# A change to a kernel

A Trainium2 kernel in Tile for eight cores. Each change is traced through the code before it is run; then its result is given, and at the end why.

## The inputs

From the reference program:

~~~python
D_MODEL = 1024
BATCH = 1
SEQ = 1024
DEPTH = 1
N_HEADS = 8
HEAD_DIM = 64
V_DIM = 2 * HEAD_DIM
ATTN_QK = N_HEADS * 2 * HEAD_DIM
ATTN_V = N_HEADS * V_DIM
Q_BLOCK = 128
POOL_WINDOWS = (2, 4, 8, 16)
N_POOL_GROUPS = len(POOL_WINDOWS)
POOL_GROUP_IN = 128
POOL_IN = N_POOL_GROUPS * POOL_GROUP_IN
POOL_GROUP_OUT = D_MODEL // N_POOL_GROUPS
N_BRANCHES = 2
IN_COLS = 2 * ATTN_QK + ATTN_V + POOL_IN + N_BRANCHES * D_MODEL
D_FF = -(-8 * D_MODEL // (3 * 256)) * 256
ALPHA = (2 * DEPTH) ** 0.25
BETA = (8 * DEPTH) ** -0.25
LN_EPS = 1e-5
RMS_EPS = 1e-5
N_MOD = 6
kernel_name = "hybrid_diffattn_multipool_deepnorm_block"
_first_inputs = setup_float32
_drawn_inputs = setup_float32
def setup_float32(seed: int = 0) -> dict:
    key = jax.random.key(0)
    ks = jax.random.split(key, 20)
    n = jax.random.normal
    f32 = jnp.float32
    L, D = DEPTH, D_MODEL
    return {
        "x": n(ks[0], (BATCH, SEQ, D), f32),
        "c": n(ks[1], (BATCH, D), f32),
        "w_ada": n(ks[2], (L, D, N_MOD * D), f32) * (0.5 * D ** -0.5),
        "b_ada": n(ks[3], (L, N_MOD * D), f32) * 0.01,
        "w_in": n(ks[4], (L, D, IN_COLS), f32) * D ** -0.5,
        "lambda_q1": n(ks[5], (L, HEAD_DIM), f32) * 0.1,
        "lambda_k1": n(ks[6], (L, HEAD_DIM), f32) * 0.1,
        "lambda_q2": n(ks[7], (L, HEAD_DIM), f32) * 0.1,
        "lambda_k2": n(ks[8], (L, HEAD_DIM), f32) * 0.1,
        "sub_g": 1.0 + 0.02 * n(ks[9], (L, V_DIM), f32),
        "w_pool": n(ks[10], (L, N_POOL_GROUPS, POOL_GROUP_IN, POOL_GROUP_OUT), f32) * POOL_GROUP_IN ** -0.5,
        "pool_scale": 1.0 + 0.1 * n(ks[11], (L, D), f32),
        "w_out": n(ks[12], (L, D, D), f32) * (BETA * D ** -0.5),
        "ln1_g": 1.0 + 0.02 * n(ks[13], (L, D), f32),
        "ln1_b": 0.02 * n(ks[14], (L, D), f32),
        "w_ffn_in": n(ks[15], (L, D, 2 * D_FF), f32) * D ** -0.5,
        "w_ffn_out": n(ks[16], (L, D_FF, D), f32) * (BETA * D_FF ** -0.5),
        "ln2_g": 1.0 + 0.02 * n(ks[17], (L, D), f32),
        "ln2_b": 0.02 * n(ks[18], (L, D), f32),
    }
def setup_float32(seed=0):
    import zlib
    import numpy as np
    out = dict(_first_inputs(seed))
    spreads = {}
    factors = {'b_ada': 8.0,
     'lambda_q1': 200.0,
     'lambda_k1': 8.0,
     'lambda_q2': 8.0,
     'lambda_k2': 8.0,
     'sub_g': 46.866,
     'pool_scale': 24.286,
     'ln1_g': 21.752,
     'ln1_b': 21.79,
     'ln2_g': 24.916,
     'ln2_b': 24.381,
     'w_ffn_in': 4.001,
     'w_ffn_out': 3.888}
    for name, (base, spread) in spreads.items():
        noise = np.random.default_rng([zlib.crc32(name.encode()), seed]).standard_normal(out[name].shape)
        drawn = base * np.exp(spread * noise) if base else spread * noise
        out[name] = __import__('jax').numpy.asarray(drawn.astype(out[name].dtype))
    for name, factor in factors.items():
        out[name] = (out[name] * factor).astype(out[name].dtype)
    return out
def setup_float32(seed=0):
    import zlib
    import numpy as np
    out = dict(_drawn_inputs(seed))
    spreads = {}
    factors = {'sub_g': 2.883, 'ln1_b': 2.696, 'ln2_g': 2.98, 'ln2_b': 2.963}
    for name, (base, spread) in spreads.items():
        noise = np.random.default_rng([zlib.crc32(name.encode()), seed]).standard_normal(out[name].shape)
        drawn = base * np.exp(spread * noise) if base else spread * noise
        out[name] = __import__('jax').numpy.asarray(drawn.astype(out[name].dtype))
    for name, factor in factors.items():
        out[name] = (out[name] * factor).astype(out[name].dtype)
    return out
def setup_inputs():
    return {k: jnp.asarray(v).astype(jnp.bfloat16) for k, v in setup_float32(0).items()}
~~~

## The kernel

This version passes the check below. Lines that stand in the diff are not repeated here, as marked.

~~~python
import numpy as np
import ml_dtypes
import concourse.bass as bass
import concourse.tile as tile
from concourse import mybir
F32 = mybir.dt.float32
BF = mybir.dt.bfloat16
AF = mybir.ActivationFunctionType
OP = mybir.AluOpType
AX = mybir.AxisListType
ALPHA = 2.0 ** 0.25
GROUPS = [list(range(8))]
DFF = 2816
def input_shard_spec():
    all8 = ("core_a", "core_b", "hbm")
    return {
        "c": (None, all8),
        "w_ada": (None, all8, None),
        "w_pool": (None, ("core_a", "core_b"), None, "hbm"),
        "pool_scale": (None, all8),
    }
def _tables():
    bf = ml_dtypes.bfloat16
    ident = np.eye(128, dtype=np.float32).astype(bf)
    qaug = np.zeros((8, 24, 1024), np.float32)
# ... lines 26 to 32 stand in the diff
        sl = 2.0 ** (-(c + 1))
        for i in range(8):
            cols = slice(128 * i, 128 * (i + 1))
            qaug[c, 3 * i, cols] = sl * loc
            qaug[c, 3 * i + 1, cols] = 1.0
            qaug[c, 3 * i + 2, cols] = 1.0
            for j in range(8):
                sg = float(np.sign(i - j))
                kc = slice(128 * j, 128 * (j + 1))
                kaug[c, 3 * i, kc] = -sg
                kaug[c, 3 * i + 1, kc] = -sl * 128 * abs(i - j)
                kaug[c, 3 * i + 2, kc] = sl * sg * loc
        diag[c] = -sl * np.abs(loc[:, None] - loc[None, :])
        half = (2, 4, 8, 16)[c // 2] // 2
        lo = np.clip(t - half, 0, 1024)
        hi = np.clip(t + half, 0, 1024)
# ... lines 49 to 70 stand in the diff
    KB = 1024
    from contextlib import ExitStack
    es = ExitStack()
    with es:
        P = es.enter_context(tc.tile_pool(name="P", bufs=1))
        big = es.enter_context(tc.tile_pool(name="big", bufs=2, space=bass.MemoryType.PSUM))
        sm = es.enter_context(tc.tile_pool(name="sm", bufs=4, space=bass.MemoryType.PSUM))
        D = es.enter_context(tc.tile_pool(name="D", bufs=1, space=bass.MemoryType.DRAM))
        es.enter_context(tc.manual_schedule(engines={E_.PE, E_.DVE, E_.Activation, E_.SP, E_.Pool}))
        def pbig():
            return big.tile([128, 1024], F32, name="pb", tag="pb")
        def psm(shape, dt=F32):
            return sm.tile(shape, dt, name="ps", tag="ps")
        blocks = [list(range(a, min(a + 4, 22))) for a in range(0, 22, 4)]
        w1 = [[P.tile([128, 8, 128 * len(b)], BF, name=f"w1_{j}_{g}") for g in range(2)] for j, b in enumerate(blocks)]
        ident = P.tile([128, 128], BF, name="ident")
        xo = P.tile([128, 1024], BF, name="xo")
        modc = P.tile([128, 48], F32, name="modc")
        g1b = P.tile([128, 1024], F32, name="g1b")
        rows = {n: P.tile([128, 1024], BF, name="row_" + n) for n in ("ln1_g", "ln1_b")}
        rv = P.tile([128, 8, 128], BF, name="rv")
        mhalf = P.tile([128, 8], F32, name="mhalf")
        moddr = D.tile([48, 128], F32, name="moddr")
        M_cm = tc.tile_pool(name="M", bufs=1)
        M = M_cm.__enter__()
        E_cm = tc.tile_pool(name="E", bufs=1, side="right")
        E = E_cm.__enter__()
        wada = E.tile([128, 6144], BF, name="wada", offset=0)
        hT = E.tile([128, 8, 1024], BF, name="hT", offset=16 * KB)
        win = [E.tile([128, 8, 128], BF, name=f"win{n}", offset=(32 + 2 * n) * KB) for n in range(3)]
        wug = E.tile([128, 8, 384], BF, name="wug", offset=38 * KB)
        xt = [E.tile([128, 1024], BF, name=f"x{t}", offset=(44 + 2 * t) * KB) for t in range(8)]
        xown = E.tile([128, 1024], BF, name="xown", offset=12 * KB)
        wo = E.tile([128, 8, 1024], BF, name="wo", offset=44 * KB)
        cc = M.tile([128, 1], BF, name="cc")
        bad = M.tile([48, 128], BF, name="bad")
        identf = M.tile([128, 128], F32, name="identf")
        qA = M.tile([128, 1024], BF, name="qA")
        qB = M.tile([128, 1024], BF, name="qB")
        kA = M.tile([128, 1024], BF, name="kA")
# ... lines 111 to 117 stand in the diff
        wps = M.tile([128, 128], BF, name="wps")
        psc = M.tile([128, 128], BF, name="psc")
        gsrc = M.tile([128, 18], F32, name="gsrc")
        gall = M.tile([128, 8, 18], F32, name="gall")
        gsrc2 = M.tile([128, 32], F32, name="gsrc2")
        gall2 = M.tile([128, 8, 32], F32, name="gall2")
        wadav = ins["w_ada"][0]
        S.dma_start(out=cc[:], in_=ins["c"][0].rearrange("(p o) -> p o", o=1))
        for h in range(2):
            SY.dma_start(out=wada[:, h * 1024:(h + 1) * 1024], in_=wadav[:, h * 1024:(h + 1) * 1024])
        pid = SY.partition_id()
# ... lines 129 to 145 stand in the diff
        S.activation(dum[:], gsrc[:, 0:1], AF.Tanh)
        dum2 = M.tile([128, 1], F32, name="dum2")
# ... lines 148 to 156 stand in the diff
        V.tensor_copy(cf[:], cc[:])
        S.activation(ct[:], cf[:], AF.Tanh, scale=0.5)
        V.scalar_tensor_tensor(ct[:], ct[:], 1.0, cf[:], OP.add, OP.mult)
        V.tensor_scalar(ca[:], ct[:], 0.5, None, OP.mult)
        pm = psm([128, 16])
        for j in range(16):
            T.matmul(pm[:, j:j + 1], wada[:, j * 128:(j + 1) * 128], ca[:], start=True, stop=True)
        st0 = M.tile([128, 2, 6], F32, name="st0")
# ... lines 165 to 174 stand in the diff
        T.transpose(pb_[:], bad[:], ident[0:48, 0:48])
        badT = M.tile([128, 48], F32, name="badT")
# ... lines 177 to 182 stand in the diff
        SY.dma_start(out=qA[64:88, :], in_=pidrow(d_qaug))
        SY.dma_start(out=qB[0:24, :], in_=pidrow(d_qaug))
        load_win(2)
        for h in range(2):
            SY.dma_start(out=wada[:, 2048 + h * 2048:4096 + h * 2048], in_=wadav[:, 2048 + h * 2048:4096 + h * 2048])
        SY.dma_start(out=diag[:], in_=pidrow(d_diag))
# ... lines 189 to 200 stand in the diff
            SY.dma_start(out=xo[16 * i:16 * i + 16, :], in_=xv[i, ds(pid, 1), :, :].rearrange("o b d -> (o b) d"))
        wov = ins["w_out"][0].rearrange("(k p) n -> p k n", p=128)
        for k in range(0, 8, 2):
            SY.dma_start(out=wo[:, k:k + 2, :], in_=wov[:, k:k + 2, :])
        for n in rows:
            SY.dma_start(out=rows[n][:], in_=ins[n][0].partition_broadcast(128))
        w1v = ins["w_ffn_in"][0].rearrange("(k p) c -> p k c", p=128)
        def load_w1(j):
            a = blocks[j][0] * 128
            n = len(blocks[j]) * 128
            for g in range(2):
                for k in range(0, 8, 4):
# ... lines 213 to 222 stand in the diff
                for j in range(4):
                    T.transpose(pt[:, j * 128:(j + 1) * 128], xt[4 * h + j][:, k * 128:(k + 1) * 128], ident[:])
                dst = hT[:, k, h * 512:(h + 1) * 512]
                if k % 2 == 1:
                    S.activation(dst, pt[:], AF.Identity, bias=modc[:, k:k + 1], scale=modc[:, 8 + k:9 + k])
                else:
                    V.tensor_scalar(dst, pt[:], modc[:, 8 + k:9 + k], modc[:, k:k + 1], OP.mult, OP.add)
        def qk(n, h):
            a, b, sc = ((qA, qB, 0.125), (kA, kB, 1.0))[n]
            pq = psm([128, 512])
            for k in range(8):
                T.matmul(pq[:], win[n][:, k, :], hT[:, k, h * 512:(h + 1) * 512], start=(k == 0), stop=(k == 7))
            hs = slice(h * 512, (h + 1) * 512)
            S.activation(a[0:64, hs], pq[0:64, :], AF.Copy, scale=sc)
            V.tensor_scalar(b[64:128, hs], pq[64:128, :], sc, None, OP.mult)
        for t in range(4):
            norm(t)
        trans(0)
# ... lines 241 to 248 stand in the diff
        th = M.tile([128, 8, 256], BF, name="th")
        sgA = M.tile([128, 8, 128], BF, name="sgA")
        pgt = M.tile([128, 8, 128], BF, name="pgt")
        pTs = M.tile([128, 8, 128], BF, name="pTs")
        def vproj(h):
            pv = psm([128, 4, 128])
            for j in range(4):
                t = 4 * h + j
                for k in range(8):
                    T.matmul(pv[:, j, :], hT[:, k, t * 128:(t + 1) * 128], win[2][:, k, :], start=(k == 0), stop=(k == 7))
            if h == 0:
                S.activation(vv[:, 0:4, :], pv[:], AF.Copy)
            else:
                V.tensor_copy(vv[:, 4:8, :], pv[:])
        lp = M.tile([128, 2, 64], F32, name="lp")
        ls = M.tile([128, 2], F32, name="ls")
        nlam = M.tile([128, 1], F32, name="nlam")
        subh = M.tile([128, 128], BF, name="subh")
        def small_prep():
            V.tensor_tensor(lp[:, 0, :], lamv[:, 0, :], lamv[:, 1, :], OP.mult)
            V.tensor_tensor(lp[:, 1, :], lamv[:, 2, :], lamv[:, 3, :], OP.mult)
            V.tensor_reduce(ls[:], lp[:], AX.X, OP.add)
            S.activation(ls[:], ls[:], AF.Exp)
            V.tensor_tensor(nlam[:], ls[:, 1:2], ls[:, 0:1], OP.subtract)
            V.tensor_scalar(nlam[:], nlam[:], -0.2, None, OP.add)
            V.tensor_scalar(subh[:], subg[:], 0.4, None, OP.mult)
            V.tensor_tensor(wps[:], wp[:], psc[:], OP.mult)
        def mod_rest():
            pm2 = psm([128, 32])
            for j in range(32):
                T.matmul(pm2[:, j:j + 1], wada[:, (16 + j) * 128:(17 + j) * 128], ca[:], start=True, stop=True)
# ... lines 280 to 286 stand in the diff
            pr_ = psm([48, 128])
            T.matmul(pr_[:], modc[:], identf[:], start=True, stop=True)
            mrow = M.tile([48, 128], F32, name="mrow")
# ... lines 290 to 300 stand in the diff
        st = {}
        def qkmm(i, m):
            q_, k_ = ((qA, kA), (qB, kB))[m]
            qs = slice(i * 128, (i + 1) * 128)
            ps = pbig()
            for h in range(2):
                isd = (i // 4 == h)
                T.matmul(ps[:, h * 512:(h + 1) * 512], q_[:, qs], k_[:, h * 512:(h + 1) * 512], start=True, stop=not isd)
                if isd:
                    T.matmul(ps[:, qs], ident[:], diag[:], start=False, stop=True)
            st[i, "ps", m] = ps
        def smax(i, m):
            if m == 0:
                st[i, "nm"] = A.tile([128, 2], F32, name="nm", bufs=3)
                st[i, "sm"] = A.tile([128, 2], F32, name="sums", bufs=3)
            V.tensor_reduce(st[i, "nm"][:, m:m + 1], st[i, "ps", m][:], AX.X, OP.max, negate=True)
        def sexp(i, m):
            pe = A.tile([128, 1024], BF, name=f"p{m}")
            S.activation(pe[:], st[i, "ps", m][:], AF.Exp, bias=st[i, "nm"][:, m:m + 1], accum_out=st[i, "sm"][:, m:m + 1])
            st[i, "p", m] = pe
        def ugp(i):
            pu = psm([128, 384])
            for k in range(8):
                T.matmul(pu[:], hT[:, k, i * 128:(i + 1) * 128], wug[:, k, :], start=(k == 0), stop=(k == 7))
            st[i, "pu"] = pu
        def ugp_evac(i):
# ... lines 327 to 334 stand in the diff
            cf_ = A.tile([128, 1], F32, name="cf_")
            V.reciprocal(rr[:], s_[:, 1:2])
# ... lines 337 to 344 stand in the diff
        def atrans(i):
            pa = psm([128, 8, 128], BF)
            for j in range(8):
                T.transpose(pa[:, j, :], st[i, "p", 0][:, j * 128:(j + 1) * 128], ident[:])
            st[i, "pa"] = pa
            st[i, "aT"] = (A.tile([128, 4, 128], BF, name="aT0"), A.tile([128, 4, 128], BF, name="aT1"))
        def acopyA(i):
            S.activation(st[i, "aT"][1][:], st[i, "pa"][:, 4:8, :], AF.Copy)
        def acopyV(i):
            V.tensor_copy(st[i, "aT"][0][:], st[i, "pa"][:, 0:4, :])
        def av(i):
            po = psm([128, 128])
# ... lines 357 to 362 stand in the diff
            G.tensor_scalar(ss[:], ss[:], st[i, "es"][:], None, OP.add)
            G.tensor_tensor(ss[:], ss[:], mhalf[:, 0:1], OP.pow)
            st[i, "ss"] = ss
        def pool1(i):
            srcs = []
            if i > 0:
                srcs.append((i - 1, 0))
            srcs.append((i, 1 if i == 0 else (3 if i == 7 else 2)))
            if i < 7:
                srcs.append((i + 1, 4))
# ... lines 373 to 433 stand in the diff
        w2 = [E.tile([128, 1024], BF, name=f"w2_{b}", offset=2 * b * KB) for b in range(22)]
        w2v = ins["w_ffn_out"][0].rearrange("(k p) n -> p k n", p=128)
        for j, blk in enumerate(blocks):
            for b in blk:
# ... lines 438 to 493 stand in the diff
            blk = blocks[j]
            n = len(blk) * 128
            pgq = psm([128, 512])
# ... lines 497 to 505 stand in the diff
            V.scalar_tensor_tensor(tht[:, 0:n], tht[:, 0:n], 1.0, pgq[:, 0:n], OP.add, OP.mult)
            V.tensor_tensor(act[:, 0:n], tht[:, 0:n], puq[:, 0:n], OP.mult)
            acts[j] = act
        def ffn2(j, hh):
            for h in hh:
                hs = slice(h * 512, (h + 1) * 512)
                for bi, b in enumerate(blocks[j]):
                    T.matmul(py2[:, hs], acts[j][:, bi * 128:(bi + 1) * 128], w2[b][:, hs], start=(b == 0), stop=(b == 21))
        for j in range(len(blocks)):
            ffn1(j)
# ... lines 516 to 532 stand in the diff
            inc = cg.remote_dma_broadcast_einops(gath[:], ob[:], remote_sem=rg, repeat="R p f -> S p R f")
            cg.wait_inc(rg, inc, acquire=[gath[:]])
        ov = out[0].rearrange("(i s b) d -> i b s d", i=8, s=8)
        for i in range(8):
            (SY if i % 2 == 0 else S).dma_start(out=ov[i], in_=gath[16 * i:16 * i + 16, :, :])
        E_cm.__exit__(None, None, None)
~~~

## The check

Each version is built for the chip and then run in the instruction-level simulator with its race detector on. The run must end, and the outputs must be finite and agree with the reference within bounds. A version can fail by a data race, a semaphore race, a deadlock, NaN or inf, wrong values, a read of memory that it has not written, or a refusal by the build. The simulator fills memory that was never written with NaN and refuses most reads of bytes that still belong to an earlier tile. Tile gives a tile its slot at its first write; tiles of one tag take their slots in the order in which the code first writes them, while other ready work may be reordered; a deadlock over slots is found when the kernel is built. The race detector takes semaphore waits and drains, with what follows from them, as order. Queue order serves between TensorE's matmuls and transposes, except in the row-tile case below; on another engine it does not order a compute instruction's write after an earlier compute instruction's read, whatever the distance. It also counts as data races, when nothing orders them, two engines on one PSUM bank and 32-partition quadrant, reads included; two matmuls from different row tiles of one tiling mode into one bank and quadrant; and two Pool instructions in which different Q7 cores both read or both write the same 16 partitions, the cores being counted from each operand's start partition. A wait on an engine's compute instruction covers its earlier compute instructions. Most reads of SBUF or PSUM bytes last written under another tensor's name are refused, padding included.

## Change 1, to the kernel above

~~~diff
--- before.py
+++ after.py
@@ -26,7 +26,6 @@
     kaug = np.zeros((8, 24, 1024), np.float32)
     diag = np.zeros((8, 128, 128), np.float32)
     band = np.zeros((8, 128, 5 * 128), np.float32)
-    invc = np.zeros((8, 128, 8), np.float32)
     loc = np.arange(128)
     t = np.arange(1024)
     for c in range(8):
@@ -49,22 +48,21 @@
         cnt = (hi - lo).astype(np.float32)
         full = ((t[:, None] >= lo[None, :]) & (t[:, None] < hi[None, :])).astype(np.float32)
         full -= np.diag(cnt)
+        full *= 0.5 / cnt[None, :]
         for b, (j, i) in enumerate([(0, 1), (0, 0), (1, 1), (7, 7), (2, 1)]):
             band[c, :, b * 128:(b + 1) * 128] = full[j * 128:(j + 1) * 128, i * 128:(i + 1) * 128]
-        invc[c] = (1.0 / cnt).reshape(8, 128).T
-    return ident, qaug.astype(bf), kaug.astype(bf), diag.astype(bf), band.astype(bf), invc
+    return ident, qaug.astype(bf), kaug.astype(bf), diag.astype(bf), band.astype(bf)
 def kernel(tc, ins, outs):
     nc = tc.nc
     V, S, T, G, SY = nc.vector, nc.scalar, nc.tensor, nc.gpsimd, nc.sync
     ds = bass.ds
-    ident_np, qaug_np, kaug_np, diag_np, band_np, invc_np = _tables()
+    ident_np, qaug_np, kaug_np, diag_np, band_np = _tables()
     d_ident = nc.inline_tensor(ident_np, name="c_ident")
     d_identf = nc.inline_tensor(np.eye(128, dtype=np.float32), name="c_identf")
     d_qaug = nc.inline_tensor(qaug_np, name="c_qaug")
     d_kaug = nc.inline_tensor(kaug_np, name="c_kaug")
     d_diag = nc.inline_tensor(diag_np, name="c_diag")
     d_band = nc.inline_tensor(band_np, name="c_band")
-    d_invc = nc.inline_tensor(0.5 * invc_np, name="c_invc")
     out = outs[0]
     x = ins["x"][0]
     E_ = mybir.EngineType
@@ -111,7 +109,6 @@
         kB = M.tile([128, 1024], BF, name="kB")
         diag = M.tile([128, 128], BF, name="diag")
         band = M.tile([128, 640], BF, name="band")
-        invc = M.tile([128, 8], F32, name="invc")
         lamv = M.tile([128, 4, 64], BF, name="lamv")
         subg = M.tile([128, 128], BF, name="subg")
         wp = M.tile([128, 128], BF, name="wp")
@@ -129,17 +126,15 @@
         SY.dma_start(out=xown[:], in_=x[ds(pid * 128, 128), :])
         S.dma_start(out=ident[:], in_=d_ident[:, :])
         S.dma_start(out=bad[:], in_=ins["b_ada"][0].rearrange("(j p) -> j p", p=128))
-        for t in range(8):
+        for t in range(4):
             SY.dma_start(out=xt[t][:], in_=x[t * 128:(t + 1) * 128, :])
         win_v = ins["w_in"][0].rearrange("(k p) c -> p k c", p=128)
         offs = [pid * 128, pid * 128 + 1024, pid * 128 + 2048, (pid // 2) * 128 + 3072, pid * 128 + 3584, pid * 128 + 4608]
         def load_win(n):
             dst = win[n][:] if n < 3 else wug[:, :, (n - 3) * 128:(n - 2) * 128]
-            SY.dma_start(out=dst, in_=win_v[:, :, ds(offs[n], 128)])
+            return SY.dma_start(out=dst, in_=win_v[:, :, ds(offs[n], 128)])
         def pidrow(src):
             return src[ds(pid, 1), :, :].rearrange("o r c -> (o r) c")
-        load_win(1)
-        load_win(0)
         G.memset(mhalf[:], -0.5)
         V.memset(gsrc[:], 1.0)
         dum = M.tile([128, 1], F32, name="dum")
@@ -148,9 +143,12 @@
         G.tensor_tensor(dum2[:], gsrc[:, 0:1], mhalf[:, 0:1], OP.pow)
         for z in (kA, kB, qA, qB):
             V.memset(z[:], 0.0)
-        def rsqrt(o, i, n=1):
-            G.tensor_scalar(o, i, 1e-5, None, OP.add)
-            G.tensor_tensor(o, o, mhalf[:, 0:n], OP.pow)
+        def rsqrt(o, i, eps=1e-5):
+            G.tensor_scalar(o, i, eps, None, OP.add)
+            G.tensor_tensor(o, o, mhalf[:, 0:1], OP.pow)
+        def after(inst, dep):
+            tc.add_manual_dep(inst.ins, dep.ins.name, mybir.DependencyInfo(
+                mybir.DependencyClass.Sync, mybir.DependencyReason.DATA), reason="keep the DMA queue clear")
         cf = M.tile([128, 1], F32, name="cf")
         ct = M.tile([128, 1], F32, name="ct")
         ca = M.tile([128, 1], BF, name="ca")
@@ -165,10 +163,11 @@
         for h in range(2):
             V.bn_stats(st0[:, h, :], xown[:, h * 512:(h + 1) * 512])
         V.bn_aggr(gsrc[:, 16:18], st0[:].rearrange("p a b -> p (a b)"))
-        V.tensor_copy(gsrc[:, 0:16], pm[:])
-        colm_cm = tc.collective(replica_groups=GROUPS, shared_outs=[gall[:], gall2[:]], sems=2)
+        rsqrt(gsrc[:, 17:18], gsrc[:, 17:18])
+        gate = V.tensor_copy(gsrc[:, 0:16], pm[:])
+        colm_cm = tc.collective(replica_groups=GROUPS, shared_outs=[gall[:], gall2[:], rv[:]], sems=3)
         colm = colm_cm.__enter__()
-        rs1, rs2 = colm.sems
+        rs1, rs2, rs = colm.sems
         inc1 = colm.remote_dma_broadcast_einops(gall[:], gsrc[:], remote_sem=rs1, repeat="R p f -> S p R f")
         colm.wait_inc(rs1, inc1, acquire=[gall[:]])
         pb_ = psm([128, 48], BF)
@@ -177,6 +176,15 @@
         V.tensor_copy(badT[:], pb_[:])
         for n in (1, 4):
             V.tensor_scalar(badT[:, 8 * n:8 * n + 8], badT[:, 8 * n:8 * n + 8], 1.0, None, OP.add)
+        after(load_win(1), gate)
+        for t in range(4, 8):
+            SY.dma_start(out=xt[t][:], in_=x[t * 128:(t + 1) * 128, :])
+        load_win(0)
+        for n, k in enumerate(("lambda_q1", "lambda_k1", "lambda_q2", "lambda_k2")):
+            SY.dma_start(out=lamv[:, n, :], in_=ins[k][0].partition_broadcast(128))
+        SY.dma_start(out=subg[:], in_=ins["sub_g"][0].partition_broadcast(128))
+        SY.dma_start(out=psc[:], in_=ins["pool_scale"][0].partition_broadcast(128))
+        SY.dma_start(out=wp[:], in_=ins["w_pool"][0].rearrange("o c e -> (o c) e"))
         for a, b in ((kA, kB), ):
             SY.dma_start(out=a[64:88, :], in_=pidrow(d_kaug))
             SY.dma_start(out=b[0:24, :], in_=pidrow(d_kaug))
@@ -189,12 +197,6 @@
         for n in range(3, 6):
             load_win(n)
         SY.dma_start(out=band[:], in_=pidrow(d_band))
-        SY.dma_start(out=invc[:], in_=pidrow(d_invc))
-        for n, k in enumerate(("lambda_q1", "lambda_k1", "lambda_q2", "lambda_k2")):
-            SY.dma_start(out=lamv[:, n, :], in_=ins[k][0].partition_broadcast(128))
-        SY.dma_start(out=subg[:], in_=ins["sub_g"][0].partition_broadcast(128))
-        SY.dma_start(out=psc[:], in_=ins["pool_scale"][0].partition_broadcast(128))
-        SY.dma_start(out=wp[:], in_=ins["w_pool"][0].rearrange("o c e -> (o c) e"))
         SY.dma_start(out=identf[:], in_=d_identf[:, :])
         xv = x.rearrange("(i s b) d -> i s b d", i=8, s=8)
         for i in range(8):
@@ -213,10 +215,8 @@
                     SY.dma_start(out=w1[j][g][:, k:k + 4, :], in_=w1v[:, k:k + 4, g * DFF + a:g * DFF + a + n])
         V.tensor_reduce(modc[:, 0:16], gall[:, :, 0:16].rearrange("p r j -> p j r"), AX.X, OP.add)
         V.tensor_tensor(modc[:, 0:16], modc[:, 0:16], badT[:, 0:16], OP.add)
-        rsx = M.tile([128, 8], F32, name="rsx")
-        rsqrt(rsx[:], gall[:, :, 17:18].rearrange("p r o -> p (r o)"), 8)
         def norm(t):
-            V.tensor_scalar(xt[t][:], xt[t][:], gall[:, t, 16:17], rsx[:, t:t + 1], OP.subtract, OP.mult)
+            V.tensor_scalar(xt[t][:], xt[t][:], gall[:, t, 16:17], gall[:, t, 17:18], OP.subtract, OP.mult)
         def trans(h):
             for k in range(8):
                 pt = psm([128, 512], BF)
@@ -241,8 +241,8 @@
         for t in range(4, 8):
             norm(t)
         qk(1, 0)
+        qk(0, 0)
         trans(1)
-        qk(0, 0)
         qk(1, 1)
         vv = M.tile([128, 8, 128], BF, name="vv")
         uu = M.tile([128, 8, 128], BF, name="uu")
@@ -280,7 +280,6 @@
             S.activation(gsrc2[:], pm2[:], AF.Copy)
             inc2 = colm.remote_dma_broadcast_einops(gall2[:], gsrc2[:], remote_sem=rs2, repeat="R p f -> S p R f")
             colm.wait_inc(rs2, inc2, acquire=[gall2[:]])
-            colm_cm.__exit__(None, None, None)
         def mod_rows():
             V.tensor_reduce(modc[:, 16:48], gall2[:].rearrange("p r j -> p j r"), AX.X, OP.add)
             V.tensor_tensor(modc[:, 16:48], modc[:, 16:48], badT[:, 16:48], OP.add)
@@ -290,11 +289,9 @@
             V.tensor_copy(mrow[:], pr_[:])
             SY.dma_start(out=moddr[:], in_=mrow[:])
             SY.dma_start(out=g1b[:], in_=modf[2048:3072].partition_broadcast(128))
+        def scale_g1():
+            G.tensor_scalar(g1b[:], g1b[:], 1.0 / ALPHA, None, OP.mult)
         modf = moddr[:].rearrange("r f -> (r f)")
-        vproj(0)
-        vproj(1)
-        mod_rest()
-        col = None
         A_cm = tc.tile_pool(name="A", bufs=2)
         A = A_cm.__enter__()
         RC = 128.0 ** -0.5
@@ -327,8 +324,8 @@
             pu = st[i, "pu"]
             S.activation(uu[:, i, :], pu[:, 0:128], AF.Copy)
             S.activation(th[:, i, :], pu[:, 128:384], AF.Tanh, scale=0.5)
-            G.tensor_scalar(th[:, i, :], th[:, i, :], 1.0, None, OP.add)
             G.tensor_tensor(sgA[:, i, :], th[:, i, 0:128], subh[:], OP.mult)
+            G.tensor_tensor(sgA[:, i, :], sgA[:, i, :], subh[:], OP.add)
         def comb(i):
             s_ = st[i, "sm"]
             rr = A.tile([128, 1], F32, name="rr")
@@ -337,8 +334,7 @@
             V.tensor_scalar(cf_[:], s_[:, 0:1], rr[:], nlam[:], OP.mult, OP.mult)
             p0, p1 = st[i, "p", 0], st[i, "p", 1]
             V.tensor_scalar(p1[:], p1[:], cf_[:], None, OP.mult)
-            G.tensor_tensor(p0[:, 768:1024], p0[:, 768:1024], p1[:, 768:1024], OP.add)
-            V.tensor_tensor(p0[:, 0:768], p0[:, 0:768], p1[:, 0:768], OP.add)
+            V.tensor_tensor(p0[:], p0[:], p1[:], OP.add)
             es_ = A.tile([128, 1], F32, name="es_")
             G.tensor_scalar(es_[:], s_[:, 0:1], s_[:, 0:1], 1e-5, OP.mult, OP.mult)
             st[i, "es"] = es_
@@ -357,6 +353,8 @@
             for j in range(8):
                 T.matmul(po[:], st[i, "aT"][j // 4][:, j % 4, :], vv[:, j, :], start=(j == 0), stop=(j == 7))
             st[i, "po"] = po
+        def rms(i):
+            po = st[i, "po"]
             sq = A.tile([128, 128], F32, name="sq")
             ss = A.tile([128, 1], F32, name="ss")
             S.activation(sq[:], po[:], AF.Square, scale=RC, accum_out=ss[:])
@@ -373,61 +371,83 @@
             pp = psm([128, 128])
             for n, (j, b) in enumerate(srcs):
                 T.matmul(pp[:], uu[:, j, :], band[:, b * 128:(b + 1) * 128], start=(n == 0), stop=(n == len(srcs) - 1))
-            S.activation(pTs[:, i, :], pp[:], AF.Copy)
+            st[i, "pp"] = pp
+        def pool1e(i):
+            S.activation(pTs[:, i, :], st[i, "pp"][:], AF.Copy)
         def pool2(i):
             p2 = psm([128, 128])
             T.matmul(p2[:], pTs[:, i, :], wps[:], start=True, stop=True)
-            V.scalar_tensor_tensor(pgt[:, i, :], p2[:], invc[:, i:i + 1], th[:, i, 128:256], OP.mult, OP.mult)
+            V.scalar_tensor_tensor(pgt[:, i, :], th[:, i, 128:256], 1.0, p2[:], OP.add, OP.mult)
         tot = [0]
         def mix(i):
             mx = A.tile([128, 128], BF, name="mx")
             mxb = A.tile([128, 128], BF, name="mxb")
             V.scalar_tensor_tensor(mx[:], st[i, "po"][:], st[i, "ss"][:], sgA[:, i, :], OP.mult, OP.mult)
             V.tensor_tensor(mxb[:], mx[:], pgt[:, i, :], OP.add)
-            tot[0] += cx.remote_dma_broadcast_einops(
+            tot[0] += colm.remote_dma_broadcast_einops(
                 rv[16 * i:16 * i + 16, :, :], mxb[:], remote_sem=rs, rearrange="R (S b) c -> S b R c")
-        cx_cm = tc.collective(replica_groups=GROUPS, shared_outs=[rv[:]], sems=1)
-        cx = cx_cm.__enter__()
-        (rs,) = cx.sems
         for i in range(10):
-            if i < 8:
+            new, c1, c2 = i < 8, 1 <= i < 9, 2 <= i
+            if new:
                 qkmm(i, 0)
                 smax(i, 0)
                 sexp(i, 0)
-            if 2 <= i:
+            if i == 0:
+                qkmm(i, 1)
+                smax(i, 1)
+                small_prep()
+                vproj(0)
+                vproj(1)
+            if c2:
+                av(i - 2)
+            if new:
+                ugp(i)
+                ugp_evac(i)
+            if c2:
+                rms(i - 2)
                 pool2(i - 2)
             if i == 0:
+                sexp(i, 1)
                 qk(0, 1)
-                small_prep()
-            if i < 8:
-                ugp(i)
-                ugp_evac(i)
-            if 1 <= i < 9:
+                mod_rest()
+            if c1:
                 comb(i - 1)
-            if i < 8:
+            if new and i:
                 qkmm(i, 1)
-            if 2 <= i:
-                mix(i - 2)
-            if i < 8:
                 smax(i, 1)
-                sexp(i, 1)
-            if 1 <= i < 9:
+            if c1:
                 atrans(i - 1)
+                pool1(i - 1)
                 acopyA(i - 1)
                 acopyV(i - 1)
-                pool1(i - 1)
-                av(i - 1)
+                pool1e(i - 1)
+            if new and i:
+                sexp(i, 1)
+            if c2:
+                mix(i - 2)
+            if i == 3:
+                scale_g1()
             if i == 1:
                 mod_rows()
                 for j in range(4):
                     load_w1(j)
-        cx.wait_inc(rs, tot[0], acquire=[rv[:]])
-        cx_cm.__exit__(None, None, None)
+        colm.wait_inc(rs, tot[0], acquire=[rv[:]])
+        colm_cm.__exit__(None, None, None)
         A_cm.__exit__(None, None, None)
         M_cm.__exit__(None, None, None)
         F = es.enter_context(tc.tile_pool(name="F", bufs=1, reuse_waits="tile"))
+        EPSA = 1e-5 / ALPHA ** 2
+        HS = [slice(0, 512), slice(512, 1024)]
+        pr = psm([128, 4, 128], BF)
+        pr2 = psm([128, 4, 128], BF)
+        for j in range(8):
+            T.transpose((pr, pr2)[j // 4][:, j % 4, :], rv[:, j, :], ident[:])
+        mT = F.tile([128, 4, 128], BF, name="mT")
+        mT2 = F.tile([128, 4, 128], BF, name="mT2")
+        gate = V.tensor_copy(mT[:], pr[:])
+        S.activation(mT2[:], pr2[:], AF.Copy)
         g2b = F.tile([128, 1024], F32, name="g2b")
-        SY.dma_start(out=g2b[:], in_=modf[5120:6144].partition_broadcast(128))
+        after(SY.dma_start(out=g2b[:], in_=modf[5120:6144].partition_broadcast(128)), gate)
         for n in ("ln2_g", "ln2_b"):
             rows[n] = F.tile([128, 1024], BF, name="row_" + n)
             SY.dma_start(out=rows[n][:], in_=ins[n][0].partition_broadcast(128))
@@ -438,56 +458,53 @@
                 SY.dma_start(out=w2[b][:], in_=w2v[:, b, :])
             if j + 4 < len(blocks):
                 load_w1(j + 4)
-        def ln_stats(pool, src, tag):
-            s6 = pool.tile([128, 2, 6], F32, name="st" + tag)
-            mv = pool.tile([128, 2], F32, name="mv" + tag)
-            rs_ = pool.tile([128, 1], F32, name="rs" + tag)
+        def residual_ln(name, ps, gb, res, g_, b_, dst):
+            t = F.tile([128, 1024], BF, name="t", tag="t")
+            s6 = F.tile([128, 2, 6], F32, name="st" + name)
+            mv = F.tile([128, 2], F32, name="mv" + name)
+            r = F.tile([128, 1], F32, name="r" + name)
             for h in range(2):
-                V.bn_stats(s6[:, h, :], src[:, h * 512:(h + 1) * 512])
+                src = ps(h)
+                V.tensor_tensor(t[:, HS[h]], src, gb[:, HS[h]], OP.mult)
+                V.tensor_tensor(t[:, HS[h]], t[:, HS[h]], res[:, HS[h]], OP.add)
+                V.bn_stats(s6[:, h, :], t[:, HS[h]])
             V.bn_aggr(mv[:], s6[:].rearrange("p a b -> p (a b)"))
-            rsqrt(rs_[:], mv[:, 1:2])
-            return mv, rs_
-        pr = psm([128, 4, 128], BF)
-        pr2 = psm([128, 4, 128], BF)
-        for j in range(8):
-            T.transpose((pr, pr2)[j // 4][:, j % 4, :], rv[:, j, :], ident[:])
-        mT = F.tile([128, 4, 128], BF, name="mT")
-        mT2 = F.tile([128, 4, 128], BF, name="mT2")
-        S.activation(mT[:], pr[:], AF.Copy)
-        V.tensor_copy(mT2[:], pr2[:])
-        z = F.tile([128, 1024], F32, name="z", tag="z")
-        s6 = F.tile([128, 2, 6], F32, name="stz")
-        mv = F.tile([128, 2], F32, name="mvz")
-        r_ = F.tile([128, 1], F32, name="rsz")
-        for h in range(2):
-            hs = slice(h * 512, (h + 1) * 512)
+            rsqrt(r[:], mv[:, 1:2], EPSA)
+            for h in range(2):
+                V.tensor_scalar(t[:, HS[h]], t[:, HS[h]], mv[:, 0:1], r[:], OP.subtract, OP.mult)
+            for h in range(2):
+                V.tensor_tensor(t[:, HS[h]], t[:, HS[h]], g_[:, HS[h]], OP.mult)
+            for h in range(2):
+                V.tensor_tensor(dst[:, HS[h]], t[:, HS[h]], b_[:, HS[h]], OP.add)
+        def wout(h):
             py = psm([128, 512])
             for k in range(8):
-                T.matmul(py[:], (mT, mT2)[k // 4][:, k % 4, :], wo[:, k, hs], start=(k == 0), stop=(k == 7))
-            V.tensor_tensor(z[:, hs], py[:], g1b[:, hs], OP.mult)
-            V.scalar_tensor_tensor(z[:, hs], xo[:, hs], ALPHA, z[:, hs], OP.mult, OP.add)
-            V.bn_stats(s6[:, h, :], z[:, hs])
+                T.matmul(py[:], (mT, mT2)[k // 4][:, k % 4, :], wo[:, k, HS[h]], start=(k == 0), stop=(k == 7))
+            return py[:]
+        x1 = F.tile([128, 1024], BF, name="x1")
+        residual_ln("z1", wout, g1b, xo, rows["ln1_g"], rows["ln1_b"], x1)
+        s6 = F.tile([128, 2, 6], F32, name="stx")
+        mv = F.tile([128, 2], F32, name="mvx")
+        r_ = F.tile([128, 1], F32, name="rx")
+        for h in range(2):
+            V.bn_stats(s6[:, h, :], x1[:, HS[h]])
         V.bn_aggr(mv[:], s6[:].rearrange("p a b -> p (a b)"))
         rsqrt(r_[:], mv[:, 1:2])
-        zb = F.tile([128, 1024], BF, name="zb")
-        x1 = F.tile([128, 1024], BF, name="x1")
-        V.tensor_scalar(zb[:], z[:], mv[:, 0:1], r_[:], OP.subtract, OP.mult)
-        V.tensor_tensor(zb[:], zb[:], rows["ln1_g"][:], OP.mult)
-        V.tensor_tensor(x1[:], zb[:], rows["ln1_b"][:], OP.add)
-        mv, r_ = ln_stats(F, x1, "x1")
         h2 = F.tile([128, 1024], BF, name="h2")
-        V.tensor_scalar(h2[:], x1[:], mv[:, 0:1], r_[:], OP.subtract, OP.mult)
-        ph = psm([128, 4, 128], BF)
-        ph2 = psm([128, 4, 128], BF)
+        ph = [psm([128, 4, 128], BF) for _ in range(2)]
         h2T = [F.tile([128, 4, 128], BF, name=f"h2T{n}") for n in range(2)]
+        for h in range(2):
+            V.tensor_scalar(h2[:, HS[h]], x1[:, HS[h]], mv[:, 0:1], r_[:], OP.subtract, OP.mult)
+            for k in range(4 * h, 4 * h + 4):
+                T.transpose(ph[h][:, k % 4, :], h2[:, k * 128:(k + 1) * 128], ident[:])
         for k in range(8):
-            T.transpose((ph, ph2)[k % 2][:, k // 2, :], h2[:, k * 128:(k + 1) * 128], ident[:])
-            if k % 2 == 0:
-                S.activation(h2T[0][:, k // 2, :], ph[:, k // 2, :], AF.Identity, bias=modc[:, 24 + k:25 + k], scale=modc[:, 32 + k:33 + k])
+            if k < 4:
+                S.activation(h2T[0][:, k, :], ph[0][:, k, :], AF.Identity, bias=modc[:, 24 + k:25 + k], scale=modc[:, 32 + k:33 + k])
             else:
-                V.tensor_scalar(h2T[1][:, k // 2, :], ph2[:, k // 2, :], modc[:, 32 + k:33 + k], modc[:, 24 + k:25 + k], OP.mult, OP.add)
+                V.tensor_scalar(h2T[1][:, k - 4, :], ph[1][:, k - 4, :], modc[:, 32 + k:33 + k], modc[:, 24 + k:25 + k], OP.mult, OP.add)
+        KO = (0, 4, 1, 5, 2, 6, 3, 7)
         FT = es.enter_context(tc.tile_pool(name="FT", bufs=2))
-        V.tensor_scalar(g2b[:], g2b[:], 0.5, None, OP.mult)
+        V.tensor_scalar(g2b[:], g2b[:], 0.5 / ALPHA, None, OP.mult)
         py2 = pbig()
         acts = {}
         def ffn1(j):
@@ -497,9 +514,9 @@
             puq = psm([128, 512])
             for g, dst in enumerate((pgq, puq)):
                 for bi in range(len(blk)):
-                    for k in range(8):
+                    for k in KO:
                         T.matmul(dst[:, bi * 128:(bi + 1) * 128], w1[j][g][:, k, bi * 128:(bi + 1) * 128],
-                                 h2T[k % 2][:, k // 2, :], start=(k == 0), stop=(k == 7))
+                                 h2T[k // 4][:, k % 4, :], start=(k == 0), stop=(k == 7))
             tht = FT.tile([128, 512], F32, name="tht")
             act = FT.tile([128, 512], BF, name="act")
             S.activation(tht[:, 0:n], pgq[:, 0:n], AF.Tanh, scale=0.5)
@@ -516,17 +533,8 @@
             if j:
                 ffn2(j - 1, (0, 1))
         ffn2(len(blocks) - 1, (0, 1))
-        z2 = F.tile([128, 1024], F32, name="z2", tag="z")
-        for h in range(2):
-            hs = slice(h * 512, (h + 1) * 512)
-            V.tensor_tensor(z2[:, hs], py2[:, hs], g2b[:, hs], OP.mult)
-            V.scalar_tensor_tensor(z2[:, hs], x1[:, hs], ALPHA, z2[:, hs], OP.mult, OP.add)
-        mv, r_ = ln_stats(F, z2, "z2")
         ob = F.tile([128, 1024], BF, name="ob")
-        zb2 = F.tile([128, 1024], BF, name="zb2")
-        V.tensor_scalar(zb2[:], z2[:], mv[:, 0:1], r_[:], OP.subtract, OP.mult)
-        V.tensor_tensor(zb2[:], zb2[:], rows["ln2_g"][:], OP.mult)
-        V.tensor_tensor(ob[:], zb2[:], rows["ln2_b"][:], OP.add)
+        residual_ln("z2", lambda h: py2[:, HS[h]], g2b, x1, rows["ln2_g"], rows["ln2_b"], ob)
         gath = E.tile([128, 8, 1024], BF, name="gath", offset=44 * KB)
         with tc.collective(replica_groups=GROUPS, shared_outs=[gath[:]], sems=1) as cg:
             (rg,) = cg.sems
~~~

### Trace

1. Hunks in order.
- `_tables`: `invc` goes; band columns are scaled by `0.5 / cnt`.
- Loads: xt 4..7, `load_win(1)`, `load_win(0)` and the small vectors move behind or around a manual dependency on `gate`.
- `rsqrt` gains `eps`; `gsrc[:, 17:18]` becomes the rstd before the broadcast; `norm` reads it from `gall`.
- One collective `colm` with three semaphores replaces `colm` and `cx`.
- `qk(0,0)` moves before `trans(1)`; `vproj` and `mod_rest` move into trip 0; `scale_g1` is new.
- `th` stays a bare tanh; `sgA`, `pgt` and `comb` change.
- `rms` and `pool1e` are split off; the loop order changes, with psm and A tags affected.
- Tail: transposes earlier, `residual_ln` in bf16 with `EPSA`, h2T split in halves with `KO`.

2. Band. `full` has source rows and output columns, so `cnt[None, :]` divides by the output token's count. The old `invc[c] = (1.0 / cnt).reshape(8, 128).T` gave row p of tile i the same token's count. Reused blocks: (0,1) serves tile 6 to tile 7, but only its first columns are nonzero and those have a full window; (2,1) touches only last columns, full as well; (0,0) and (7,7) carry their own edge counts. `full -= np.diag(cnt)` scales to -0.5. Interior values are powers of two, exact in bf16; edge values round by under half a percent. The factor 0.5 moved from `d_invc`, and `(th + 1) * p2` supplies the rest. The algebra agrees.

3. Could the manual dependency close a cycle on SP? `gate` is `V.tensor_copy(gsrc[:, 0:16], pm[:])`. It needs pm, hence the first two wada DMAs and cc, and shares gsrc with the xown statistics. All those DMAs precede `after(load_win(1), gate)`. xt 4..7 come behind it, but `norm(t)` for them is later on V than gate. win0 and win1 are first read by `qk`, later still. lamv, subg, psc and wp are written before `small_prep`. `wo` overlays xt at 44 KB and waits for `trans(1)`; everything needed up to there, win0 included for the moved `qk(0,0)`, stands earlier on SP. No cycle.

4. gsrc column 17: `bn_aggr` on V writes 16:18, Pool adds eps and takes the power in place with `mhalf`, memset earlier. Both Pool operations use the same partitions on the same cores. The broadcast reads gsrc in code order after these writes. Core r's xown is `x[ds(pid * 128, 128)]`, so `gall[:, t, 17:18]` is the rstd of tile t. Both pointer scalars in `norm` are fp32.

5. Collective. rs1, rs2 and rs are distinct, so does any wait accept another stream's increments? `inc1` waits on rs1, `inc2` on rs2, `tot[0]` on rs: no. `rv` is offered to peers from the start; its only local reads are the transposes after `colm.wait_inc(rs, tot[0], acquire=[rv[:]])`, and nothing local but the broadcasts in `mix` writes it. `colm_cm.__exit__` now follows that wait and precedes `M_cm.__exit__`. The mod_rest wait needs only the peers' trip 0, which depends on no later trip.

6. Trip 0. PE: qkmm(0,0) and (0,1) take both big slots, then vproj twice, ugp(0), qk(0,1), mod_rest. The query columns used are 0:128, from `qk(0,0)`; keys 0:1024 come from `qk(1,0)` and `qk(1,1)`; `qk(0,1)` fills columns 512:1024, first read at trip 4. `small_prep` writes subh before `ugp_evac(0)` reads it. `sexp(0,1)` lands before qkmm(1,1) needs its big slot. psm order pv, pv, pu, pq, pm2: the fifth waits for the first pv, evacuated by ACT before that point. vv is complete before av(0) at trip 2.

7. Trip 2, psm order: po(0), pu(2), p2(0), pa(1), pp(1). po(0) lives until `mix(0)` at the end, while pp is a fifth tile on four slots. Does pp wait for something that waits for pp? If pp took another slot, pu or p2 is freed already. If it had to take po's, it would wait for mix(0) on V; V's earlier work is pool2, comb(1), smax(2,1), acopyV(1), which need PE's p2, qkmm(2,1) and pa(1), all before pool1(1). mix needs ss, from ACT's square and Pool, both before pool1e. Only ACT's `pool1e` and `sexp(2,1)` hang on pp, and mix needs neither. The chain ends.

8. A tags at trip i. p0(i) needs p0(i-2) free: last read by atrans(i-2) in trip i-1. aT(i-1) is read by av in trip i+1, two live at most. es_(i-2) is read by rms before comb(i-1) writes the next slot. sums has three slots, read by comb one trip later. Last trips: i=8 runs comb(7), pool1(7) with tiles 6 and 7, and av(6); i=9 runs av(7), pool2(7), mix(7). pTs(i-2) comes from pool1e one trip earlier.

9. mod_rows at trip 1 writes g1b through moddr; `scale_g1` at trip 3 divides it by ALPHA on Pool, SBUF only. `wout` reads it later. `pgt`, `mix` and residual_ln each take one PSUM tensor operand, which the Trainium skill's PSUM page permits for VectorE.

10. Tail. py·g1/ALPHA + x is the old sum over ALPHA, and `EPSA = 1e-5 / ALPHA ** 2` makes the norm equal. g2b gets `0.5 / ALPHA`, keeping the tanh half. `ph[0]` is read by ACT and `ph[1]` by V, separate psm tiles, so the Trainium skill's PSUM collision rule is met; the transposes precede the reads. h2T uses `k // 4, k % 4` on both sides; KO starts at 0 and ends at 7, matching start and stop. modc columns stay 24+k and 32+k. Tag "t" has one slot; its first tile is last read when x1 is written, well before z2. `after(g2b, gate)` waits on the mT copy, which needs only rv. F shrinks (z and zb become a bf16 t), so no space sum is needed.

11. Precision: t is bf16 through product, sum, normalisation and gain. Statistics remain fp32. Each rounding is about 2^-9 relative and the normalised values are not cancelled strongly; the old zb was bf16 already. Large ln2 gains scale output and error together. The bounds are not printed, so a modest doubt remains.

12. Weighing: no cycle, unordered access or illegal operand was found. The riskiest new access is rv's early exposure under a shared collective, closed by its own semaphore `rs` and `acquire=[rv[:]]`; next is the fifth psm tile, closed by mix not depending on pp. Residual doubt sits on bf16 residual accuracy and the builder's handling of the manual Sync edges. The forecast is a pass.

Verdict before the run: it passes the check (chance of passing: 79 in 100).

### Result

The version passed the check.

## Why change 1 passed

A near version read memory that it had not written, or went out of bounds:

~~~text
concourse.bass_interp.WorkerFailure: Worker process crashed during simulation: 1 (exit code 1), 2 (exit code 1), 3 (exit code 1), 4 (exit code 1), 5 (exit code 1), 6 (exit code 1), 7 (exit code 1), 8 (exit code 1)
Worker 1 raised RuntimeError: Attempt to read data for sbuf tensor subh_420 (id: 76) accessed memory that's uninitialized
(The other workers' errors are in this exception's `raised`, and on stderr.)
~~~

From that version to this one:

~~~diff
--- before.py
+++ after.py
@@ -181,4 +181,9 @@
             SY.dma_start(out=xt[t][:], in_=x[t * 128:(t + 1) * 128, :])
         load_win(0)
+        for n, k in enumerate(("lambda_q1", "lambda_k1", "lambda_q2", "lambda_k2")):
+            SY.dma_start(out=lamv[:, n, :], in_=ins[k][0].partition_broadcast(128))
+        SY.dma_start(out=subg[:], in_=ins["sub_g"][0].partition_broadcast(128))
+        SY.dma_start(out=psc[:], in_=ins["pool_scale"][0].partition_broadcast(128))
+        SY.dma_start(out=wp[:], in_=ins["w_pool"][0].rearrange("o c e -> (o c) e"))
         for a, b in ((kA, kB), ):
             SY.dma_start(out=a[64:88, :], in_=pidrow(d_kaug))
@@ -193,9 +198,4 @@
             load_win(n)
         SY.dma_start(out=band[:], in_=pidrow(d_band))
-        for n, k in enumerate(("lambda_q1", "lambda_k1", "lambda_q2", "lambda_k2")):
-            SY.dma_start(out=lamv[:, n, :], in_=ins[k][0].partition_broadcast(128))
-        SY.dma_start(out=subg[:], in_=ins["sub_g"][0].partition_broadcast(128))
-        SY.dma_start(out=psc[:], in_=ins["pool_scale"][0].partition_broadcast(128))
-        SY.dma_start(out=wp[:], in_=ins["w_pool"][0].rearrange("o c e -> (o c) e"))
         SY.dma_start(out=identf[:], in_=d_identf[:, :])
         xv = x.rearrange("(i s b) d -> i s b d", i=8, s=8)
@@ -396,4 +396,5 @@
                 qkmm(i, 1)
                 smax(i, 1)
+                small_prep()
                 vproj(0)
                 vproj(1)
@@ -409,5 +410,4 @@
                 sexp(i, 1)
                 qk(0, 1)
-                small_prep()
                 mod_rest()
             if c1:
~~~

The easiest place to break is trip 0, where program order must put the write of `subh` before its first read. `ugp_evac(0)` now contains `G.tensor_tensor(sgA[:, i, :], th[:, i, 0:128], subh[:], OP.mult)` and a second read in the following `OP.add`. The only writer is `V.tensor_scalar(subh[:], subg[:], 0.4, None, OP.mult)` inside `small_prep`. In this version `small_prep()` stands right after `smax(i, 1)` in the `i == 0` arm, ahead of `vproj(0)` and of `ugp_evac(i)`, so the Pool reads have a traced writer to wait for.

The near version called `small_prep()` after `qk(0, 1)`, which comes after `ugp_evac(0)`. Its message names `subh_420` as "uninitialized", which fits: a read coded before the write has no producer to wait for. Tile orders conflicting accesses by the order in which the code makes them, and the simulator refuses a compute read like this one of bytes never written. The simulator's part of the rule comes from the stated check and the message.

The kernel before the change had the same order right: its `small_prep()` ran in trip 0 before `ugp(i)` and `ugp_evac(i)`. The near version also loaded `subg` and its neighbours later, but that alone leaves no read without a writer.

On a chip. No chip run of this version is shown, and a pass in the simulator leaves that open.

The trace in hindsight. Step 6 decided it: "`small_prep` writes subh before `ugp_evac(0)` reads it" is the line the near run confirms, though step 12 ranked `rv` and the fifth psm tile as riskier.

Step 2 is false in "Interior values are powers of two": the diagonal is (1 - cnt) * 0.5 / cnt, which is -1/4, -3/8, -7/16 and -15/32 for windows 2, 4, 8 and 16. All are still exact in bf16.

Step 10 is false in "needs only rv": the copy reads `pr`, made by transposes that also read `ident`. No cycle follows.

Step 9 is false in "`wout` reads it later": `wout` reads only `mT`, `mT2` and `wo`. `g1b` is read in `residual_ln`, as `gb`. That read still comes after `scale_g1` in code order.

The pass settles the bf16 residual doubt of step 11, whose bounds are not printed, and the doubt of step 12 about the manual Sync edges, for this simulator.

To carry over. When a change moves a helper that prepares a small tile, or reorders the blocks of a loop's first trip, find the first read of each tile the helper writes and check that the call stands before it in code order in that trip.
